# A change to a kernel

A Trainium2 kernel in Tile. Each change is traced through the code before it is run; then its result is given, and at the end why.

## The inputs

From the reference program:

~~~python
D_MODEL = 1024
BATCH = 1
SEQ = 128
DEPTH = 2
DEC_BATCH = 1
DEC_SEQ = 256
PAST_LEN = 128
GRID_W = 64
DN_HEADS = D_MODEL // 128
DN_DK = 128
DN_DV = 128
DN_CHUNK = 64
CONV_K = 3
SC_WIDTH = D_MODEL
ATT_HEADS = D_MODEL // 128
ATT_KV_HEADS = ATT_HEADS // 4
HEAD_DIM = 128
Q_BLOCK = 128
ROPE_THETA = 10000.0
MLP_HIDDEN = 4 * D_MODEL
N_BRANCH = 3
RMS_EPS = 1e-6
IN_SIZES = (DN_HEADS * DN_DK, DN_HEADS * DN_DK, DN_HEADS * DN_DV, DN_HEADS * DN_DV, 2 * DN_HEADS, 2 * DN_HEADS, SC_WIDTH, SC_WIDTH, SC_WIDTH, ATT_HEADS * HEAD_DIM, ATT_KV_HEADS * HEAD_DIM, ATT_KV_HEADS * HEAD_DIM, N_BRANCH * D_MODEL)
IN_TOTAL = sum(IN_SIZES)
kernel_name = "hybrid_flow_prefix_trunk_step"
~~~

The reference program's inputs, by name, type and shape:

~~~text
x_prompt: float32 [1, 128, 1024]
x_sample: float32 [1, 256, 1024]
cache_k: float32 [1, 2, 128, 2, 128]
cache_v: float32 [1, 2, 128, 2, 128]
state_dn: float32 [1, 2, 2, 8, 128, 128]
c: float32 [1, 1024]
c_ctx: float32 [1024]
w_mod: float32 [2, 1024, 6144]
b_mod: float32 [2, 6144]
g_pre_mix: float32 [2, 1024]
g_post_mix: float32 [2, 1024]
g_pre_mlp: float32 [2, 1024]
g_post_mlp: float32 [2, 1024]
w_in: float32 [2, 1024, 11808]
w_conv_dn: float32 [2, 3, 3072]
a_log: float32 [2, 2, 8]
dt_bias: float32 [2, 2, 8]
g_dn_out: float32 [2, 128]
w_conv_sc: float32 [2, 3, 1024]
g_q: float32 [2, 128]
g_k: float32 [2, 128]
w_br_dn: float32 [2, 1024, 1024]
w_br_sc: float32 [2, 1024, 1024]
w_br_att: float32 [2, 1024, 1024]
w_out: float32 [2, 1024, 1024]
w_mlp_up: float32 [2, 1024, 4096]
w_mlp_down: float32 [2, 4096, 1024]
~~~

## The kernel

This version passes the check below. Parts that the changes do not touch are left out, as marked.

~~~python
from contextlib import ExitStack
import numpy as np
import concourse.bass as bass
import concourse.tile as tile
from concourse import mybir
F32 = mybir.dt.float32
F32R = mybir.dt.float32r
AF = mybir.ActivationFunctionType
ALU = mybir.AluOpType
AX = mybir.AxisListType
ADD, SUB, MUL = ALU.add, ALU.subtract, ALU.mult
P = 128
L = 2
H = 8
T = 384
EPS = 1e-6
STREAMS = ((0, 128), (128, 384))
CW = 1088
W_DK, W_DQ, W_DV, W_SB, W_SCG, W_SX, W_MG = 0, 8, 16, 24, 32, 40, 48
W_BRDN, W_BRSC, W_BRATT, W_OUT, W_UP, W_DOWN = 72, 80, 88, 96, 104, 136
NW = 168
RATE_A = 4
SHARE = 3
RATE_B = 2
def build(tc, aps):
    nc = tc.nc
    PE, ACT, DVE, POOL, SP = nc.tensor, nc.scalar, nc.vector, nc.gpsimd, nc.sync
    top = ExitStack()
    const = top.enter_context(tc.tile_pool(name="const", bufs=1))
    wp = top.enter_context(tc.tile_pool(name="wp", bufs=3))
    hp = top.enter_context(tc.tile_pool(name="hp", bufs=1))
    tr = top.enter_context(tc.tile_pool(name="tr", bufs=5))
    sm = top.enter_context(tc.tile_pool(name="sm", bufs=1))
    dram = top.enter_context(tc.tile_pool(name="dram", bufs=2, space=bass.MemoryType.DRAM))
    pmm = top.enter_context(tc.tile_pool(name="pmm", bufs=4, space=bass.MemoryType.PSUM))
    pax = top.enter_context(tc.tile_pool(name="pax", bufs=4, space=bass.MemoryType.PSUM))
    def trt(name="tr"):
        return tr.tile([P, T], F32, tag="tr", name=name)
    def mmtile():
        return pmm.tile([P, 512], F32, tag="mm", name="mm")
    def axtile():
        return pax.tile([P, 512], F32, tag="ax", name="ax")
    ident = const.tile([P, P], F32, name="ident")
    ones = const.tile([P, P], F32, name="ones")
    utri = const.tile([P, P], F32, name="utri")
    ltri = const.tile([P, P], F32, name="ltri")
    sel = const.tile([P, 3, 3], F32, name="sel")
    delta = const.tile([P, 2, 3, 32], F32, name="delta")
    rc = const.tile([P, 2, P], F32, name="rc")
    rs = const.tile([P, 2, P], F32, name="rs")
    mhalf = const.tile([P, 48], F32, name="mhalf")
    xe = const.tile([P, 2, 3, P], F32, name="xe")
    csil = const.tile([P, 8, 32], F32, name="csil")
    bmod = const.tile([P, L, 6, 8], F32, name="bmod")
    gn = const.tile([P, L, 4, 8], F32, name="gn")
    mod = const.tile([P, L, 6, 2, 8], F32, name="mod")
    gpre = const.tile([P, L, 2, 2, 8], F32, name="gpre")
    gpost = const.tile([P, L, 2, 2, 8], F32, name="gpost")
    cdn = const.tile([P, L, 24, 3], F32, name="cdn")
    csc = const.tile([P, L, 8, 3], F32, name="csc")
    gdn = const.tile([P, L], F32, name="gdn")
    gqc = const.tile([P, L], F32, name="gqc")
    alog = const.tile([P, L, 16], F32, name="alog")
    dtb = const.tile([P, L, 16], F32, name="dtb")
    h_hi = [hp.tile([P, T], F32R, tag=f"hh{k}", name=f"hh{k}") for k in range(8)]
    h_lo = [hp.tile([P, T], F32R, tag=f"hl{k}", name=f"hl{k}") for k in range(8)]
    xt = [hp.tile([P, T], F32, tag=f"xt{k}", name=f"xt{k}") for k in range(8)]
    ot = [hp.tile([P, T], F32, tag=f"ot{k}", name=f"ot{k}") for k in range(8)]
    a_hi = [hp.tile([P, T], F32R, tag=f"ah{k}", name=f"ah{k}") for k in range(8)]
    a_lo = [hp.tile([P, T], F32R, tag=f"al{k}", name=f"al{k}") for k in range(8)]
    aacts = list(zip(a_hi, a_lo))
    S = {}
    fetched = {}
    def fetch(key):
        kind = key[0]
        if kind == "w":
            src, n = aps["wf"][key[1], key[2]], 1024
        elif kind == "q":
            src, n = aps["wq"][key[1], key[2], key[3]], 1024
        elif kind == "g":
            src, n = aps["wdg"][key[1], key[2], key[3]], 1024
        elif kind == "k":
            src, n = aps["wkv"][key[1], key[2], key[3]], 1088
        else:
            src, n = aps["wmod"][key[1], key[2], key[3]], 1024
        raw = wp.tile([P, CW], F32, tag="wr", name="wr")
        SP.dma_start(raw[:, :n], src)
        if kind == "m":
            fetched[key] = raw
            return
        hi = wp.tile([P, CW], F32R, tag="wh", name="wh")
        lo = wp.tile([P, CW], F32R, tag="wl", name="wl")
        ACT.copy(hi[:, :n], raw[:, :n])
        S["nw"] = S.get("nw", 0) + 1
        eng = POOL if S["nw"] % SHARE == 0 else DVE
        eng.tensor_tensor(out=lo[:, :n], in0=raw[:, :n], in1=hi[:, :n].bitcast(F32), op=SUB)
        fetched[key] = (hi, lo)
    def rsqrt(src, n, tag):
        y = sm.tile([P, n], F32, tag=tag + "y", name=tag + "y", bufs=2)
        t = sm.tile([P, n], F32, tag=tag + "t", name=tag + "t", bufs=2)
        POOL.tensor_tensor(out=y, in0=src, in1=mhalf[:, :n], op=ALU.pow)
        DVE.tensor_tensor(out=t, in0=y, in1=y, op=MUL)
        DVE.tensor_tensor(out=t, in0=t, in1=src, op=MUL)
        DVE.tensor_scalar(out=t, in0=t, scalar1=-0.5, scalar2=1.5, op0=MUL, op1=ADD)
        DVE.tensor_tensor(out=y, in0=y, in1=t, op=MUL)
        return y
    def stats(src, k, ps):
        sq = trt("sq")
        ACT.activation(out=sq, in_=src, func=AF.Square)
        for t in range(3):
            PE.matmul(ps[:, 0:3], lhsT=sq[:, t * P:(t + 1) * P], rhs=sel[:, t, :],
                      start=k == 0 and t == 0, stop=k == 7 and t == 2)
    def bcast_rsqrt(ps):
        ms = sm.tile([P, 3], F32, tag="n_ms", name="n_ms", bufs=2)
        DVE.tensor_scalar(out=ms, in0=ps[:, 0:3], scalar1=EPS, scalar2=None, op0=ADD)
        y = rsqrt(ms, 3, "n_")
        dg = trt("dg")
        ACT.mul(dg[:, 0:P], ident, y[:, 0:1])
        for t in (1, 2):
            DVE.tensor_scalar(out=dg[:, t * P:(t + 1) * P], in0=ident, scalar1=y[:, t:t + 1], scalar2=None, op0=MUL)
        rb = axtile()
        for t in range(3):
            PE.matmul(rb[:, t * P:(t + 1) * P], lhsT=ones, rhs=dg[:, t * P:(t + 1) * P], start=True, stop=True)
        return rb
    def split(k, src):
        ACT.copy(a_hi[k], src)
        POOL.tensor_tensor(out=a_lo[k], in0=src, in1=a_hi[k].bitcast(F32), op=SUB)
    def fm_mm(ps, w, acts, first=True, last=True):
        hi, lo = w
        for k, (ah, al) in enumerate(acts):
            wh, wl = hi[:, k * P:(k + 1) * P], lo[:, k * P:(k + 1) * P]
            PE.matmul(ps[:, :T], lhsT=wh, rhs=ah, start=first and k == 0, stop=False)
            PE.matmul(ps[:, :T], lhsT=wh, rhs=al, start=False, stop=False)
            PE.matmul(ps[:, :T], lhsT=wl, rhs=ah, start=False, stop=last and k == 7)
    hacts = list(zip(h_hi, h_lo))
    items = []
    threads = []
    done = set()
    def X(fn, *a):
        items.append(((), lambda _: fn(*a)))
    def advance(th, n):
        for _ in range(n):
            try:
                next(th[0])
            except StopIteration:
                threads.remove(th)
                done.add(th[2])
                return False
        return True
    def START(name, rate, gen, *a):
        items.append(((), lambda _: threads.append([gen(*a), rate, name])))
    def JOIN(*names):
        def run(_):
            for name in names:
                while name not in done:
                    for th in list(threads):
                        advance(th, 1)
        items.append(((), run))
    def G(keys, fn):
        items.append((tuple(keys), fn))
    def FM(l, row, acts, evac):
        def run(ch):
            ps = mmtile()
            fm_mm(ps, ch[0], acts)
            evac(ps)
        G([("w", l, row)], run)
    def TM(kind, l, g, n, evac):
        st = {}
        def half(kh):
            def run(ch):
                hi, lo = ch[0]
                if kh == 0:
                    st["ps"] = [mmtile() for _ in range(3)]
                for t in range(3):
                    ps = st["ps"][t]
                    for k in range(4):
                        kk = kh * 4 + k
                        ah = h_hi[kk][:, t * P:(t + 1) * P]
                        al = h_lo[kk][:, t * P:(t + 1) * P]
                        wh, wl = hi[:, k * n:(k + 1) * n], lo[:, k * n:(k + 1) * n]
                        PE.matmul(ps[:, :n], lhsT=ah, rhs=wh, start=kk == 0, stop=False)
                        PE.matmul(ps[:, :n], lhsT=ah, rhs=wl, start=False, stop=False)
                        PE.matmul(ps[:, :n], lhsT=al, rhs=wh, start=False, stop=kk == 7)
                    if kh == 1:
                        evac(t, ps)
            return run
        G([(kind, l, g, 0)], half(0))
        G([(kind, l, g, 1)], half(1))
    def setup():
        SP.dma_start(csil[:, :, 0:2], aps["cond"])
        for t_, n_ in ((sel, "sel"), (ident, "ident"), (bmod, "bmod"), (gn, "gn")):
            SP.dma_start(t_, aps[n_])
        POOL.memset(csil[:, :, 2:32], 0.0)
        POOL.memset(mhalf, -0.5)
        POOL.memset(ones, 1.0)
        POOL.memset(xe, 0.0)
        th = const.tile([P, 8, 2], F32, name="cth")
        cr = const.tile([P, 8, 2], F32, name="craw")
        DVE.tensor_copy(cr, csil[:, :, 0:2])
        ACT.activation(out=th, in_=cr, func=AF.Tanh, scale=0.5)
        DVE.scalar_tensor_tensor(out=th, in0=th, scalar=1.0, in1=cr, op0=ADD, op1=MUL)
        DVE.tensor_scalar(out=csil[:, :, 0:2], in0=th, scalar1=0.5, scalar2=None, op0=MUL)
    def late_consts():
        for t_, n_ in ((utri, "utri"), (ltri, "ltri"), (delta, "delta"), (rc, "rc"), (rs, "rs"), (cdn, "cdn"),
                       (csc, "csc"), (gdn, "gdn"), (gqc, "gqc")):
            SP.dma_start(t_, aps[n_])
        for t_, n_ in ((alog, "alog"), (dtb, "dtb")):
            SP.dma_start(t_, aps[n_].partition_broadcast(P))
    def modpiece(l, piece):
        st = {}
        def run_k(k):
            def run(ch):
                raw = ch[0]
                if k == 0:
                    st["ps"] = axtile()
                for j in range(4):
                    PE.matmul(st["ps"][32 * j:32 * j + 32, :256], lhsT=csil[:, k, :],
                              rhs=raw[:, j * 256:(j + 1) * 256], start=k == 0, stop=k == 7,
                              tile_position=(0, 32 * j))
                if k == 7:
                    done()
            return run
        def done():
            row = trt("modrow")
            ACT.copy(row[:, :256], st["ps"][:, :256])
# ... lines 226 to 230 left out
            for c in range(2):
                DVE.tensor_tensor(out=mod[:, l, piece, c, :].rearrange("p (j b) -> p j b", b=2),
                                  in0=v[:, c], in1=bm, op=ADD)
                i, kind = divmod(piece, 3)
                if kind == 1:
                    DVE.scalar_tensor_tensor(out=gpre[:, l, i, c, :], in0=mod[:, l, piece, c, :], scalar=1.0,
                                             in1=gn[:, l, 2 * i, :], op0=ADD, op1=MUL)
                elif kind == 2:
                    DVE.tensor_tensor(out=gpost[:, l, i, c, :], in0=mod[:, l, piece, c, :],
                                      in1=gn[:, l, 2 * i + 1, :], op=MUL)
        return [([("m", l, piece, k)], run_k(k)) for k in range(8)]
    def make_h(l, i, ps):
        rb = bcast_rsqrt(ps)
        for k in range(8):
            t = trt("ht")
            DVE.tensor_tensor(out=t, in0=rb[:, :T], in1=xt[k], op=MUL)
            for c, (a, b) in enumerate(STREAMS):
                DVE.tensor_scalar(out=t[:, a:b], in0=t[:, a:b], scalar1=gpre[:, l, i, c, k:k + 1],
                                  scalar2=mod[:, l, 3 * i, c, k:k + 1], op0=MUL, op1=ADD)
            ACT.copy(h_hi[k], t)
            POOL.tensor_tensor(out=h_lo[k], in0=t, in1=h_hi[k].bitcast(F32), op=SUB)
    def post_evac(l, i, f, src):
        if f == 0:
            S["ss"] = axtile()
        stats(src, f, S["ss"])
        for c, (a, b) in enumerate(STREAMS):
            DVE.tensor_scalar(out=ot[f][:, a:b], in0=src[:, a:b], scalar1=gpost[:, l, i, c, f:f + 1],
                              scalar2=None, op0=MUL)
    def residual(want_stats):
        rb = bcast_rsqrt(S["ss"])
        ps = axtile() if want_stats else None
        for k in range(8):
            DVE.tensor_tensor(out=ot[k], in0=rb[:, :T], in1=ot[k], op=MUL)
            (DVE if k % 2 else POOL).tensor_tensor(out=xt[k], in0=xt[k], in1=ot[k], op=ADD)
            if want_stats:
                stats(xt[k], k, ps)
        return ps
    def layer(l):
        st = {}
        def pre0():
            for k in range(8):
                SP.dma_start(xt[k], aps["x"][:, k, :])
            ps = S["pre"] = axtile()
            for k in range(8):
                stats(xt[k], k, ps)
        def pre_h():
            if l == 0:
                S["xdram"] = aps["x"]
            else:
                xd = S["xdram"] = dram.tile([P, 8, T], F32, name="xd")
                for k in range(8):
                    SP.dma_start(xd[:, k, :], xt[k])
            make_h(l, 0, S["pre"])
        def open_mixer():
            es = st["es"] = ExitStack()
            mk = lambda n, b=1: es.enter_context(tc.tile_pool(name=n + str(l), bufs=b))
            st["kq"] = mk("kq", 2)
            at = st["at"] = mk("at")
            st["dn"] = mk("dn")
            st["KTp"] = at.tile([P, 2, P], F32, name="KTp")
            st["KTs"] = at.tile([P, 2, T], F32, name="KTs")
            st["V"] = at.tile([P, 4, 2, P], F32, name="V")
            st["cq"] = at.tile([P, 2, P], F32, name="cq")
            st["sq"] = at.tile([P, 2, P], F32, name="sq")
            SP.dma_start(st["KTs"][:, :, 0:P], aps["ckT"][l])
            SP.dma_start(st["V"][:, 3], aps["cv"][l])
            gkb = st["gkb"] = at.tile([P, P], F32, name="gkb")
            SP.dma_start(gkb, aps["gkb"][l].partition_broadcast(P))
            gqb = trt("gqb")
            SP.dma_start(gqb[:, :P], aps["gqb"][l].partition_broadcast(P))
            gq = gqb[:, :P].unsqueeze(1).to_broadcast([P, 2, P])
            POOL.tensor_tensor(out=st["cq"], in0=rc, in1=gq, op=MUL)
            POOL.tensor_tensor(out=st["sq"], in0=rs, in1=gq, op=MUL)
            st["bt"] = sm.tile([P, 2, 8, 3], F32, tag="bt", name="bt")
            st["z"] = sm.tile([P, 2, 8, 3], F32, tag="z", name="z")
        def rope(dst, t1, u):
            d, a, b = (v.rearrange("p n (x h m) -> p n x h m", x=2, h=2) for v in (dst, t1, u))
            for hf in range(2):
                for n in range(dst.shape[1]):
                    DVE.tensor_tensor(out=d[:, n, :, hf], in0=a[:, n, :, hf], in1=b[:, n, :, 1 - hf], op=ADD)
        def evac_k(t, ps):
            at = st["at"]
            ss = at.tile([P, 2], F32, tag="kss", name="kss", bufs=2)
            for kv in range(2):
                junk = trt("junk")
                ACT.activation(out=junk[:, :P], in_=ps[:, kv * P:(kv + 1) * P], func=AF.Square,
                               accum_out=ss[:, kv:kv + 1])
            DVE.tensor_scalar(out=ss, in0=ss, scalar1=1.0 / P, scalar2=EPS, op0=MUL, op1=ADD)
            r = rsqrt(ss, 2, "k_")
# ... lines 320 to 324 left out
            ACT.activation(out=st["bt"][:, :, :, t], in_=ps[:, 256:272].rearrange("p (d h) -> p d h", d=2),
                           func=AF.Tanh, scale=0.5)
            if t == 0:
                SP.dma_start(aps["nk"][l], knv)
                src = knv
            else:
                t1 = trt("kt1")
                u = trt("ku")
                t1v, uv = (v[:, :256].rearrange("p (n d) -> p n d", n=2) for v in (t1, u))
                POOL.tensor_tensor(out=t1v, in0=knv, in1=rc[:, t - 1:t, :].to_broadcast([P, 2, P]), op=MUL)
                DVE.tensor_tensor(out=uv, in0=knv, in1=rs[:, t - 1:t, :].to_broadcast([P, 2, P]), op=MUL)
                rope(knv, t1v, uv)
# ... lines 337 to 341 left out
            if t == 0:
                ACT.mul(st["KTp"], p2, gqc[:, l:l + 1])
            else:
                ACT.copy(st["KTs"][:, :, t * P:(t + 1) * P], p2)
        def evac_v(t, ps):
            ACT.copy(st["V"][:, t], ps[:, :256].rearrange("p (n d) -> p n d", n=2))
            DVE.tensor_tensor(out=st["z"][:, :, :, t], in0=ps[:, 256:272].rearrange("p (d h) -> p d h", d=2),
                              in1=dtb[:, l, :].rearrange("p (d h) -> p d h", d=2), op=ADD)
            if t == 0:
                SP.dma_start(aps["nv"][l], st["V"][:, 0])
        def gates():
            C = lambda n: sm.tile([P, 48], F32, tag=n, name=n)
            z = st["z"].rearrange("p d h t -> p (d h t)")
            bt = st["bt"].rearrange("p d h t -> p (d h t)")
            DVE.tensor_scalar(out=bt, in0=bt, scalar1=1.0, scalar2=None, op0=ADD)
            e, s, w, a = C("ge"), C("gs"), C("gw"), C("ga")
            ACT.activation(out=e, in_=z, func=AF.Abs)
            ACT.activation(out=e, in_=e, func=AF.Exp, scale=-1.0)
            DVE.tensor_scalar(out=s, in0=e, scalar1=2.0, scalar2=None, op0=ADD)
            DVE.reciprocal(out=s, in_=s)
            DVE.tensor_tensor(out=s, in0=s, in1=e, op=MUL)
            DVE.tensor_tensor(out=w, in0=s, in1=s, op=MUL)
            DVE.tensor_scalar(out=a, in0=w, scalar1=1.0 / 17, scalar2=None, op0=MUL)
            for c in (15, 13, 11, 9, 7, 5, 3):
                DVE.scalar_tensor_tensor(out=a, in0=a, scalar=1.0 / c, in1=w, op0=ADD, op1=MUL)
            DVE.scalar_tensor_tensor(out=a, in0=a, scalar=1.0, in1=s, op0=ADD, op1=MUL)
            DVE.tensor_scalar(out=w, in0=z, scalar1=0.0, scalar2=None, op0=ALU.max)
            DVE.scalar_tensor_tensor(out=a, in0=a, scalar=2.0, in1=w, op0=MUL, op1=ADD)
            ea = sm.tile([P, 16], F32, name="gea")
            ACT.activation(out=ea, in_=alog[:, l, :], func=AF.Exp)
            g = sm.tile([P, 16, 3], F32, name="gg")
# ... lines 373 to 391 left out
            scr = dram.tile([48, P], F32, name="scr")
            SP.dma_start(scr, row[:48, :P])
            st["scr"] = scr
        def conv(src, w, dst, c0):
            ACT.mul(dst, src, w[:, 1:2])
            for a, b in STREAMS:
                DVE.scalar_tensor_tensor(out=dst[:, a + 1:b], in0=src[:, a:b - 1], scalar=w[:, 0:1],
                                         in1=dst[:, a + 1:b], op0=MUL, op1=ADD)
                DVE.scalar_tensor_tensor(out=dst[:, a:b - 1], in0=src[:, a + 1:b], scalar=w[:, 2:3],
                                         in1=dst[:, a:b - 1], op0=MUL, op1=ADD)
        def evac_qkv(h, which):
            def run(ps):
# ... lines 404 to 408 left out
                if which < 2:
                    d = kq.tile([P, T], F32, tag="QT" if which == 0 else "KT", name="QK")
# ... lines 411 to 416 left out
                if which < 2:
                    ss = kq.tile([P, 3], F32, tag="ssq" if which == 0 else "ssk", name="ss")
# ... lines 419 to 424 left out
                if which > 0:
                    tok = kq.tile([P, 3, P], F32, tag="Kt" if which == 1 else "Vt", name="tok")
# ... lines 427 to 429 left out
        def evac_dg(g):
            def run(t, ps):
                kq = st["kq"]
                if t == 0:
                    st["sg", g] = kq.tile([P, 3, 256], F32, tag="sg", name="sg", bufs=1)
                th = trt("gth")
                ACT.activation(out=th[:, :256], in_=ps[:, :256], func=AF.Tanh, scale=0.5)
                DVE.scalar_tensor_tensor(out=st["sg", g][:, t, :], in0=th[:, :256], scalar=1.0, in1=ps[:, :256],
                                         op0=ADD, op1=MUL)
            return run
        sel3 = lambda v, h: v.rearrange("p (d h t) -> p d h t", d=2, h=8)[:, :, h, :]
        def rows(h):
            return st["scr"].rearrange("(d h t) f -> d h t f", d=2, h=8)[:, h]
        def delta_a(h):
# ... lines 444 to 446 left out
            W = lambda n, s, b=1: dn.tile([P] + s, F32, tag=n, name=n, bufs=b)
            KT, QT, ssk = st["KT", h], st["QT", h], st["ssk", h]
            gc, egc, bt = sel3(st["gc"], h), sel3(st["egc"], h), st["bt"][:, :, h, :]
            E = W("E", [2, 3, P], 2)
# ... lines 451 to 477 left out
            M = W("M", [2, 3, P])
# ... lines 479 to 516 left out
        def delta_b(h):
            dn = st["dn"]
            W = lambda n, s, b=1: dn.tile([P] + s, F32, tag=n, name=n, bufs=b)
# ... lines 520 to 536 left out
            NT = W("NT", [2, 3, P])
# ... lines 538 to 565 left out
            def kstate(probs, Sx):
                pk = axtile()
                for j, (d, t) in enumerate(probs):
                    PE.matmul(pk[:, j * P:(j + 1) * P], lhsT=KT[:, t * P:(t + 1) * P], rhs=Sx[:, d, :],
                              start=True, stop=True)
                for j, (d, t) in enumerate(probs):
                    DVE.scalar_tensor_tensor(out=R[:, d, t, :], in0=pk[:, j * P:(j + 1) * P],
                                             scalar=cS[:, d, t:t + 1], in1=R[:, d, t, :], op0=MUL, op1=ADD)
# ... lines 574 to 627 left out
        def evac_q(g):
            def run(t, ps):
                at = st["at"]
                if t == 0:
                    st["qss", g] = at.tile([P, 3, 2], F32, tag="qss", name="qss", bufs=2)
# ... lines 633 to 654 left out
        def attn_scale(g):
            at = st["at"]
            ss = st["qss", g].rearrange("p t n -> p (t n)")
            ms = at.tile([P, 6], F32, tag="qms", name="qms", bufs=2)
            DVE.tensor_scalar(out=ms, in0=ss, scalar1=1.0 / P, scalar2=EPS, op0=MUL, op1=ADD)
            r = rsqrt(ms, 6, "q_")
            sc = at.tile([P, 3, 2], F32, tag="qsc", name="qsc", bufs=2)
            DVE.tensor_scalar(out=sc.rearrange("p t n -> p (t n)"), in0=r, scalar1=P ** -0.5, scalar2=None, op0=MUL)
            st["qsc", g] = sc
        def attn():
            for h in range(8):
                while ("qsc", h // 2) not in st:
                    yield
                yield from attn_head(h)
        def attn_head(h):
# ... lines 670 to 672 left out
            PT = at.tile([P, 3, 256], F32, tag="PT", name="PT")
            PT0 = at.tile([P, P], F32, tag="PT0", name="PT0")
            mx = at.tile([P, 3], F32, tag="mx", name="mx", bufs=2)
            smx = at.tile([P, 3], F32, tag="smx", name="smx", bufs=2)
            for t in range(3):
# ... lines 678 to 684 left out
                p = at.tile([P, T], F32, tag="p", name="p", bufs=2)
# ... lines 686 to 705 left out
        def evac_sc(f, which):
            def run(ps):
                kq = st["kq"]
                if which == 0:
                    c = st["scx"] = kq.tile([P, T], F32, tag="scx", name="scx", bufs=1)
                    ACT.copy(c, ps[:, :T])
                elif which == 1:
                    p = trt("scp")
                    DVE.tensor_tensor(out=p, in0=ps[:, :T], in1=st["scx"], op=MUL)
                    c = st["scc"] = kq.tile([P, T], F32, tag="scc", name="scc", bufs=1)
# ... lines 716 to 721 left out
        def evac_mg(f, keep=False):
            def run(ps):
                kq = st["kq"]
                th = st["gth", f] = xt[f] if keep else kq.tile([P, T], F32, tag="mg", name="mgth", bufs=2)
                ACT.activation(out=th, in_=ps[:, :T], func=AF.Tanh, scale=0.5)
            return run
        def evac_y(f, first):
            def run(ps):
                th, mix = st["gth", f], xt[f]
                if first:
                    DVE.scalar_tensor_tensor(out=mix, in0=th, scalar=1.0, in1=ps[:, :T], op0=ADD, op1=MUL)
                else:
                    DVE.scalar_tensor_tensor(out=th, in0=th, scalar=1.0, in1=ps[:, :T], op0=ADD, op1=MUL)
                    POOL.tensor_tensor(out=mix, in0=mix, in1=th, op=ADD)
            return run
        def split_mix(f):
            DVE.tensor_scalar(out=xt[f], in0=xt[f], scalar1=0.5, scalar2=None, op0=MUL)
            split(f, xt[f])
        if l == 0:
            X(setup)
            X(pre0)
            items.extend(modpiece(0, 1) + modpiece(0, 0))
            X(late_consts)
        X(pre_h)
# ... lines 746 to 749 left out
        def qkv(h):
            FM(l, W_DK + h, hacts, evac_qkv(h, 1))
            FM(l, W_DQ + h, hacts, evac_qkv(h, 0))
            FM(l, W_DV + h, hacts, evac_qkv(h, 2))
        def merge(f, wrow, br, first):
            if not first:
                FM(l, W_MG + 8 * br + f, hacts, evac_mg(f))
            FM(l, wrow + f, aacts, evac_y(f, first))
        def scf(f):
            FM(l, W_SCG + f, hacts, evac_sc(f, 0))
            FM(l, W_SX + f, hacts, evac_sc(f, 1))
            FM(l, W_SB + f, hacts, evac_sc(f, 2))
        def qgroup(g):
            TM("q", l, g, 256, evac_q(g))
            X(attn_scale, g)
        qkv(0)
        START(("at", l), 4, attn)
        fills = [(2, lambda g=g: qgroup(g)) for g in range(4)]
        fills += [(1, lambda f=f: FM(l, W_MG + 16 + f, hacts, evac_mg(f, True))) for f in range(8)]
        fills.append((0, lambda: JOIN(("at", l))))
        fills += [(1, lambda f=f: merge(f, W_BRATT, 2, True)) for f in range(8)]
        fills += [(3, lambda f=f: scf(f)) for f in range(8)]
        fills += [(2, lambda f=f: merge(f, W_BRSC, 1, False)) for f in range(8)]
        total = sum(c for c, _ in fills) + 21 + 8
        used, fi = 0, 0
        for h in range(9):
# ... lines 776 to 779 left out
            if h % 2 == 1:
                used += 2
                TM("g", l, h // 2, 256, evac_dg(h // 2))
            while fi < len(fills) and (used + 3 < total * (h + 1) / 8.6 or h == 8):
                used += fills[fi][0]
                fills[fi][1]()
# ... lines 786 to 794 left out
        for f in range(8):
            X(lambda f=f: split(f, ot[f]))
        m2 = list(spread)
        def more(n):
            for _ in range(min(n, len(m2))):
                items.append(m2.pop(0))
        for f in range(8):
            merge(f, W_BRDN, 0, False)
            more(2)
        for f in range(8):
            X(split_mix, f)
        def reload_x():
            for k in range(8):
                SP.dma_start(xt[k], S["xdram"][:, k, :])
        X(reload_x)
        for f in range(8):
            FM(l, W_OUT + f, aacts, lambda ps, f=f: post_evac(l, 0, f, ps[:, :T]))
            more(1)
        def open_mlp():
            st["es"].close()
            es = st["es2"] = ExitStack()
            mp = es.enter_context(tc.tile_pool(name=f"mlp{l}", bufs=1))
            st["u"] = list(aacts) + [(mp.tile([P, T], F32R, tag=f"uh{k}", name=f"uh{k}"),
                                      mp.tile([P, T], F32R, tag=f"ul{k}", name=f"ul{k}")) for k in range(8)]
        def mid():
            make_h(l, 1, residual(True))
        X(mid)
        X(open_mlp)
        m2 = modpiece(l, 5)
        if l + 1 < L:
            m2 += modpiece(l + 1, 1) + modpiece(l + 1, 0)
        def evac_up(k):
            def run(ps):
                r, u = trt("relu"), trt("u2")
                ACT.activation(out=r, in_=ps[:, :T], func=AF.Relu)
                DVE.tensor_tensor(out=u, in0=ps[:, :T], in1=r, op=MUL)
                hi, lo = st["u"][k]
                ACT.copy(hi, u)
                POOL.tensor_tensor(out=lo, in0=u, in1=hi.bitcast(F32), op=SUB)
            return run
        def down(m, hf):
            w = W_DOWN + 4 * m + 2 * hf
            box = {}
            def run(j):
                def go(ch):
                    if j == 0:
                        box["ps"] = mmtile()
                    ps = box["ps"]
                    fm_mm(ps, ch[0], st["u"][8 * j:8 * j + 8], j == 0, j == 1)
                    if j == 1:
                        if hf == 0:
                            ACT.copy(ot[m], ps[:, :T])
                        else:
                            DVE.tensor_tensor(out=ot[m], in0=ps[:, :T], in1=ot[m], op=ADD)
                            post_evac(l, 1, m, ot[m])
                return go
            for j in range(2):
                G([("w", l, w + j)], run(j))
        for hf in range(2):
            for k in range(16):
                FM(l, W_UP + 16 * hf + k, hacts, evac_up(k))
                more(1)
            for m in range(8):
                down(m, hf)
        def end():
            st["es2"].close()
            if l + 1 < L:
                S["pre"] = residual(True)
            else:
                residual(False)
                for k in range(8):
                    SP.dma_start(aps["y"][:, k, :], xt[k])
        X(end)
    for l in range(L):
        layer(l)
    order = [key for keys, _ in items for key in keys]
    nxt = used = 0
    ahead = 2
    for keys, fn in items:
        used += len(keys)
        while nxt < min(len(order), used + ahead):
            fetch(order[nxt])
            nxt += 1
        fn([fetched.pop(k) for k in keys])
        if keys:
            for th in list(threads):
                advance(th, th[1])
    top.close()
def constants():
    i = np.arange(P)
    c = {"ident": np.eye(P, dtype=np.float32)}
    c["utri"] = (i[:, None] <= i[None, :]).astype(np.float32)
    c["ltri"] = (i[:, None] >= i[None, :]).astype(np.float32)
    sel = np.zeros((P, 3, 3), np.float32)
    for t in range(3):
        sel[:, t, t] = 1.0 / 1024
    c["sel"] = sel
    delta = np.zeros((P, 2, 3, 32), np.float32)
    for p in range(P):
        delta[p, 0, :, p % 32] = 1.0
        delta[p, 1, :, 31 - p % 32] = 1.0
    c["delta"] = delta
    freqs = np.float32(10000.0) ** (-np.arange(32, dtype=np.float32) / np.float32(32))
    tok = np.arange(256)
    row, col = (tok // 64).astype(np.float32), (tok % 64).astype(np.float32)
    rc = np.zeros((256, 2, 2, 32), np.float32)
    rs = np.zeros((256, 2, 2, 32), np.float32)
    for x, v in enumerate((row, col)):
        ang = v[:, None] * freqs
        rc[:, x] = np.cos(ang)[:, None, :]
        rs[:, x, 0] = np.sin(ang)
        rs[:, x, 1] = -np.sin(ang)
    c["rc"] = rc.reshape(2, P, P).transpose(1, 0, 2)
    c["rs"] = rs.reshape(2, P, P).transpose(1, 0, 2)
    return c
def layout(d):
    a = {k: np.asarray(v) for k, v in d.items()}
    o = constants()
    x = np.concatenate([a["x_prompt"][0], a["x_sample"][0]], 0)
# ... lines 914 to 933 left out
    def fm(m):
        return m.reshape(L, 8, P, -1, P).transpose(0, 3, 2, 1, 4).reshape(L, -1, P, 1024)
    def tm(m, n):
        return m.reshape(L, 2, 4, P, -1, n).transpose(0, 4, 1, 3, 2, 5).reshape(L, -1, 2, P, 4 * n)
    dn = a["w_mlp_down"].reshape(L, 4, 8, P, 8, P).transpose(0, 4, 1, 3, 2, 5).reshape(L, 32, P, 1024)
    o["wf"] = np.concatenate([fm(v) for v in (dk, dq, dv, sb, scg, sx, mg, a["w_br_dn"], a["w_br_sc"], a["w_br_att"],
                                              a["w_out"], a["w_mlp_up"])] + [dn], axis=1)
    o["wq"] = tm(aq, 256)
    o["wdg"] = tm(dg, 256)
    o["wkv"] = tm(np.concatenate([ak, db, av, da], axis=2), 272)
    return {k: np.ascontiguousarray(v, dtype=v.dtype) for k, v in o.items()}
OUTS = {"y": (P, 8, T), "nk": (L, P, 2, P), "nv": (L, P, 2, P), "ns": (L, 8, P, 2, P)}
def kernel(**inputs):
    import concourse.bacc as bacc
    from concourse.bass_utils import run_bass_kernel_spmd
    nc = bacc.Bacc("TRN2", target_bir_lowering=False, num_devices=1)
    arrays = {f"in_{k}": v for k, v in layout(inputs).items()}
    aps = {k[3:]: nc.dram_tensor(k, v.shape, mybir.dt.from_np(v.dtype), kind="ExternalInput").ap()
           for k, v in arrays.items()}
    for k, s in OUTS.items():
        aps[k] = nc.dram_tensor(f"out_{k}", s, F32, kind="ExternalOutput").ap()
# ... lines 955 to 957 left out
    y = r["out_y"].transpose(2, 1, 0).reshape(T, 1024)
    return (y[:P].reshape(1, P, 1024), y[P:].reshape(1, 256, 1024),
            r["out_nk"].reshape(1, L, P, 2, P), r["out_nv"].reshape(1, L, P, 2, P),
            np.ascontiguousarray(r["out_ns"].transpose(0, 3, 1, 2, 4)).reshape(1, L, 2, 8, P, P))
~~~

## The check

Each version is built for the chip and then run in the instruction-level simulator with its race detector on. The run must end, and the outputs must be finite and agree with the reference within bounds. A version can fail by a data race, a semaphore race, a deadlock, NaN or inf, wrong values, a read of memory that it has not written, or a refusal by the build. The simulator fills memory that was never written with NaN and refuses most reads of bytes that still belong to an earlier tile. Tile gives a tile its slot at its first write; tiles of one tag take their slots in the order in which the code first writes them, while other ready work may be reordered; a deadlock over slots is found when the kernel is built. The race detector takes semaphore waits and drains, with what follows from them, as order. Queue order serves between TensorE's matmuls and transposes, except in the row-tile case below; on another engine it does not order a compute instruction's write after an earlier compute instruction's read, whatever the distance. It also counts as data races, when nothing orders them, two engines on one PSUM bank and 32-partition quadrant, reads included; two matmuls from different row tiles of one tiling mode into one bank and quadrant; and two Pool instructions in which different Q7 cores both read or both write the same 16 partitions, the cores being counted from each operand's start partition. A wait on an engine's compute instruction covers its earlier compute instructions. Most reads of SBUF or PSUM bytes last written under another tensor's name are refused, padding included.

## Change 1, to the kernel above

~~~diff
--- before.py
+++ after.py
@@ -22,18 +22,247 @@
 RATE_A = 4
 SHARE = 3
 RATE_B = 2
+class Op:
+    __slots__ = ("i", "eng", "call", "a", "k", "cls", "cost", "deps", "outs", "need", "tiles", "prio", "left", "ready",
+                 "start", "end", "kind", "ins")
+PSUM_TAGS = ("mm", "ax")
+DRAM_TAGS = ("scr", "xd")
+class Recorder:
+    def __init__(self):
+        self.ops, self.cls = [], "bg"
+        self.tag, self.cap = {}, {}
+        self.acc, self.masks, self.uses = {}, {}, {}
+    def region(self, ap):
+        if self.tag[ap.tensor.name] in DRAM_TAGS:
+            return 0, 1, 1
+        key = (tuple(map(tuple, ap.ap)), ap.offset)
+        if key not in self.masks:
+            (ps, pn), rest = key[0][0], key[0][1:]
+            p0, f0 = divmod(ap.offset, ps) if ps else (0, ap.offset)
+            offs = [f0]
+            for st, n in rest:
+                offs = [o + st * j for o in offs for j in range(n)] if st else offs
+            m = 0
+            for o in offs:
+                m |= 1 << o
+            self.masks[key] = (p0, p0 + pn, m)
+        return self.masks[key]
+    def record(self, eng, real, method, a, k):
+        op = Op()
+        op.i, op.eng, op.call, op.a, op.k, op.cls = len(self.ops), eng, getattr(real, method), a, k, self.cls
+        isap = lambda v: type(v).__name__ == "AP"
+        outs, ins = [], []
+        for j, v in enumerate(a):
+            if isap(v):
+                (outs if j == 0 and "out" not in k else ins).append(v)
+        for n, v in k.items():
+            if isap(v):
+                (outs if n in ("out", "accum_out") else ins).append(v)
+        op.kind = method
+        op.deps, op.need, op.tiles = {}, [], set()
+        op.cost = cost(op, method, outs, ins, self.tag)
+        op.outs = [v.tensor.name for v in outs]
+        op.ins = [v.tensor.name for v in ins]
+        for v, w in [(v, 0) for v in ins] + [(v, 1) for v in outs]:
+            name = v.tensor.name
+            if name.startswith("in_") or name.startswith("out_"):
+                continue
+            if name not in self.acc:
+                assert w, (name, method)
+                self.acc[name], self.uses[name] = [], 0
+                op.need.append(name)
+            if name not in op.tiles:
+                op.tiles.add(name)
+                self.uses[name] += 1
+            p0, p1, m = self.region(v)
+            ps = self.tag[name] in PSUM_TAGS
+            keep = []
+            for o, q0, q1, mm, ww in self.acc[name]:
+                hit = (w or ww) and o is not op and (
+                    (p0 < q1 and q0 < p1 and m & mm) or (ps and o.eng != eng))
+                if hit:
+                    true = ww and not w
+                    op.deps[o] = op.deps.get(o, False) or true or (ww and eng == "PE" and False)
+                if not (hit and w and p0 <= q0 and q1 <= p1 and not (mm & ~m)):
+                    keep.append((o, q0, q1, mm, ww))
+            keep.append((op, p0, p1, m, w))
+            self.acc[name] = keep
+        self.ops.append(op)
+        return op
+class Pool:
+    def __init__(self, rec, tc, es, name, bufs=1, **k):
+        self.rec, self.bufs = rec, bufs
+        self.pool = es.enter_context(tc.tile_pool(name=name, bufs=bufs, **k))
+    def tile(self, shape, dt, tag=None, name=None, bufs=None):
+        tag, bufs = tag or name, bufs or self.bufs
+        t = self.pool.tile(shape, dt, tag=tag, name=name, bufs=bufs)
+        self.rec.tag[t.tensor.name] = tag
+        assert self.rec.cap.setdefault(tag, bufs) == bufs, tag
+        return t
+class Eng:
+    def __init__(self, rec, name, real):
+        self.rec, self.name, self.real = rec, name, real
+    def __getattr__(self, method):
+        return lambda *a, **k: self.rec.record(self.name, self.real, method, a, k)
+def size(ap):
+    n = 1
+    for _, c in ap.ap[1:]:
+        n *= c
+    return n
+def cost(op, method, outs, ins, tag):
+    n = max(size(v) for v in outs[:1] + ins)
+    ps = any(tag.get(v.tensor.name) in PSUM_TAGS for v in outs + ins)
+    if op.eng == "PE":
+        n = size(outs[0])
+        fast = outs and ins[0].dtype == F32R and n >= 256
+        if "tile_position" in op.k:
+            return n * 4 / 2.4 / 4 + 12
+        return n * (1 if fast else 4) / 2.4 + 2
+    if op.eng == "ACT":
+        c = 51 + n * 0.833 + (0 if ps else 42)
+        if any(type(op.k.get(x)).__name__ == "AP" for x in ("bias", "scale")) or method == "mul":
+            c += 93
+        return c + (95 if "accum_out" in op.k else 0)
+    if op.eng == "DVE":
+        fast = method in ("tensor_scalar", "tensor_copy") and not ps
+        c = 69 + n * 1.042 * (0.5 if fast else 1)
+        if method in ("tensor_scalar", "scalar_tensor_tensor") and len(ins) > (1 if method == "tensor_scalar" else 2):
+            c += 58
+        return c
+    if op.eng == "POOL":
+        if method == "memset":
+            return 35 + n * 0.833
+        if method == "affine_select":
+            return 160 + n * 0.83
+        if method == "tensor_copy":
+            return 120 + n * 3.34
+        return (150 + n * 2.1) if op.k.get("op") != ALU.pow else 640 + 100 * n
+    nb = n * outs[0].shape[0] * 4
+    return max(60.0, nb / 360.0)
+LAT = {"PE": 140.0, "ACT": 140.0, "DVE": 130.0, "POOL": 130.0, "SP": 1900.0}
+CROSS = 60.0
+def schedule(rec, par):
+    import heapq
+    ops = rec.ops
+    users = [[] for _ in ops]
+    for o in ops:
+        o.left = len(o.deps) + len(o.need)
+        o.ready = 0.0
+        o.prio = o.i - par["off"].get((o.eng, o.cls), 0)
+        for d in o.deps:
+            users[d.i].append(o)
+    uses = dict(rec.uses)
+    relt = {}
+    queue = {}
+    for o in ops:
+        for t in o.need:
+            queue.setdefault(rec.tag[t], []).append((o, t))
+    for q in queue.values():
+        q.reverse()
+    free = {tg: [0.0] * rec.cap[tg] for tg in queue}
+    engs = ("PE", "ACT", "DVE", "POOL", "SP")
+    now = {e: 0.0 for e in engs}
+    avail = {e: [] for e in engs}
+    future = {e: [] for e in engs}
+    dma = 0.0
+    hw = 0.0
+    def enable(o):
+        heapq.heappush(future[o.eng], (o.ready, o.prio, o.i))
+    def grant(tg):
+        q, f = queue[tg], free[tg]
+        while q and f:
+            t = heapq.heappop(f)
+            o, _ = q.pop()
+            o.ready = max(o.ready, t)
+            o.left -= 1
+            if o.left == 0:
+                enable(o)
+    for o in ops:
+        if o.left == 0:
+            enable(o)
+    for tg in list(queue):
+        grant(tg)
+    done = 0
+    order = []
+    while done < len(ops):
+        best = None
+        for e in engs:
+            t = now[e]
+            while future[e] and future[e][0][0] <= t:
+                r, p, i = heapq.heappop(future[e])
+                heapq.heappush(avail[e], (p, i))
+            if avail[e]:
+                c = (t, e)
+            elif future[e]:
+                c = (future[e][0][0], e)
+            else:
+                continue
+            if best is None or c < best:
+                best = c
+        assert best is not None, "nothing can be scheduled"
+        t, e = best
+        if not avail[e]:
+            now[e] = t
+            while future[e] and future[e][0][0] <= t:
+                r, p, i = heapq.heappop(future[e])
+                heapq.heappush(avail[e], (p, i))
+        p, i = heapq.heappop(avail[e])
+        o = ops[i]
+        o.start = t
+        if e == "SP":
+            now[e] = max(t + 50, hw)
+            hw = max(t, hw) + 450
+            dma = max(dma, hw + 1100) + o.cost
+            o.end = dma
+        else:
+            o.end = now[e] = t + o.cost
+        order.append(o)
+        done += 1
+        for u in users[i]:
+            raw = u.deps[o]
+            if u.eng == e:
+                r = o.start if not raw else (o.end + (LAT[e] if e != "PE" else 0) if raw else o.end)
+                if e == "SP":
+                    r = o.end + LAT[e] if raw else o.start
+            else:
+                r = o.end + LAT[e] + CROSS
+                if u.eng == "PE":
+                    r += par["margin"] if u.cls == "bg" else par["gmargin"]
+            u.ready = max(u.ready, r)
+            u.left -= 1
+            if u.left == 0:
+                enable(u)
+        for n in o.tiles:
+            relt[n] = max(relt.get(n, 0.0), o.end + LAT[e] + (CROSS if e != "SP" else 0))
+            uses[n] -= 1
+            if uses[n] == 0 and rec.tag[n] in free:
+                tg = rec.tag[n]
+                heapq.heappush(free[tg], relt[n])
+                grant(tg)
+    order.sort(key=lambda o: (o.start, o.i))
+    return order
+PAR = {"off": {("PE", "gemm"): -1500, ("ACT", "w"): 300, ("DVE", "w"): 300, ("SP", "w"): 300}, "margin": 300.0, "gmargin": 0.0}
+def run_schedule(rec):
+    order = schedule(rec, PAR)
+    print("PREDICTED", max(o.end for o in order) / 1e3, "ops", len(order))
+    return order
 def build(tc, aps):
     nc = tc.nc
-    PE, ACT, DVE, POOL, SP = nc.tensor, nc.scalar, nc.vector, nc.gpsimd, nc.sync
+    rec = Recorder()
+    PE, ACT, DVE, POOL, SP = (Eng(rec, n, r) for n, r in (
+        ("PE", nc.tensor), ("ACT", nc.scalar), ("DVE", nc.vector), ("POOL", nc.gpsimd), ("SP", nc.sync)))
     top = ExitStack()
-    const = top.enter_context(tc.tile_pool(name="const", bufs=1))
-    wp = top.enter_context(tc.tile_pool(name="wp", bufs=3))
-    hp = top.enter_context(tc.tile_pool(name="hp", bufs=1))
-    tr = top.enter_context(tc.tile_pool(name="tr", bufs=5))
-    sm = top.enter_context(tc.tile_pool(name="sm", bufs=1))
-    dram = top.enter_context(tc.tile_pool(name="dram", bufs=2, space=bass.MemoryType.DRAM))
-    pmm = top.enter_context(tc.tile_pool(name="pmm", bufs=4, space=bass.MemoryType.PSUM))
-    pax = top.enter_context(tc.tile_pool(name="pax", bufs=4, space=bass.MemoryType.PSUM))
+    const = Pool(rec, tc, top, "const", bufs=1)
+    wp = Pool(rec, tc, top, "wp", bufs=3)
+    hp = Pool(rec, tc, top, "hp", bufs=1)
+    tr = Pool(rec, tc, top, "tr", bufs=5)
+    sm = Pool(rec, tc, top, "sm", bufs=1)
+    dram = Pool(rec, tc, top, "dram", bufs=2, space=bass.MemoryType.DRAM)
+    kqp = Pool(rec, tc, top, "kq", bufs=2)
+    atp = Pool(rec, tc, top, "at")
+    dnp = Pool(rec, tc, top, "dn")
+    pmm = Pool(rec, tc, top, "pmm", bufs=4, space=bass.MemoryType.PSUM)
+    pax = Pool(rec, tc, top, "pax", bufs=4, space=bass.MemoryType.PSUM)
     def trt(name="tr"):
         return tr.tile([P, T], F32, tag="tr", name=name)
     def mmtile():
@@ -72,6 +301,10 @@
     S = {}
     fetched = {}
     def fetch(key):
+        rec.cls = "w"
+        fetch_(key)
+        rec.cls = "bg"
+    def fetch_(key):
         kind = key[0]
         if kind == "w":
             src, n = aps["wf"][key[1], key[2]], 1024
@@ -91,9 +324,7 @@
         hi = wp.tile([P, CW], F32R, tag="wh", name="wh")
         lo = wp.tile([P, CW], F32R, tag="wl", name="wl")
         ACT.copy(hi[:, :n], raw[:, :n])
-        S["nw"] = S.get("nw", 0) + 1
-        eng = POOL if S["nw"] % SHARE == 0 else DVE
-        eng.tensor_tensor(out=lo[:, :n], in0=raw[:, :n], in1=hi[:, :n].bitcast(F32), op=SUB)
+        DVE.tensor_tensor(out=lo[:, :n], in0=raw[:, :n], in1=hi[:, :n].bitcast(F32), op=SUB)
         fetched[key] = (hi, lo)
     def rsqrt(src, n, tag):
         y = sm.tile([P, n], F32, tag=tag + "y", name=tag + "y", bufs=2)
@@ -127,11 +358,13 @@
         POOL.tensor_tensor(out=a_lo[k], in0=src, in1=a_hi[k].bitcast(F32), op=SUB)
     def fm_mm(ps, w, acts, first=True, last=True):
         hi, lo = w
+        rec.cls = "gemm"
         for k, (ah, al) in enumerate(acts):
             wh, wl = hi[:, k * P:(k + 1) * P], lo[:, k * P:(k + 1) * P]
             PE.matmul(ps[:, :T], lhsT=wh, rhs=ah, start=first and k == 0, stop=False)
             PE.matmul(ps[:, :T], lhsT=wh, rhs=al, start=False, stop=False)
             PE.matmul(ps[:, :T], lhsT=wl, rhs=ah, start=False, stop=last and k == 7)
+        rec.cls = "bg"
     hacts = list(zip(h_hi, h_lo))
     items = []
     threads = []
@@ -173,6 +406,7 @@
                     st["ps"] = [mmtile() for _ in range(3)]
                 for t in range(3):
                     ps = st["ps"][t]
+                    rec.cls = "gemm"
                     for k in range(4):
                         kk = kh * 4 + k
                         ah = h_hi[kk][:, t * P:(t + 1) * P]
@@ -181,6 +415,7 @@
                         PE.matmul(ps[:, :n], lhsT=ah, rhs=wh, start=kk == 0, stop=False)
                         PE.matmul(ps[:, :n], lhsT=ah, rhs=wl, start=False, stop=False)
                         PE.matmul(ps[:, :n], lhsT=al, rhs=wh, start=False, stop=kk == 7)
+                    rec.cls = "bg"
                     if kh == 1:
                         evac(t, ps)
             return run
@@ -282,11 +517,8 @@
                     SP.dma_start(xd[:, k, :], xt[k])
             make_h(l, 0, S["pre"])
         def open_mixer():
-            es = st["es"] = ExitStack()
-            mk = lambda n, b=1: es.enter_context(tc.tile_pool(name=n + str(l), bufs=b))
-            st["kq"] = mk("kq", 2)
-            at = st["at"] = mk("at")
-            st["dn"] = mk("dn")
+            st["kq"], st["at"], st["dn"] = kqp, atp, dnp
+            at = atp
             st["KTp"] = at.tile([P, 2, P], F32, name="KTp")
             st["KTs"] = at.tile([P, 2, T], F32, name="KTs")
             st["V"] = at.tile([P, 4, 2, P], F32, name="V")
@@ -811,11 +1043,9 @@
             FM(l, W_OUT + f, aacts, lambda ps, f=f: post_evac(l, 0, f, ps[:, :T]))
             more(1)
         def open_mlp():
-            st["es"].close()
-            es = st["es2"] = ExitStack()
-            mp = es.enter_context(tc.tile_pool(name=f"mlp{l}", bufs=1))
-            st["u"] = list(aacts) + [(mp.tile([P, T], F32R, tag=f"uh{k}", name=f"uh{k}"),
-                                      mp.tile([P, T], F32R, tag=f"ul{k}", name=f"ul{k}")) for k in range(8)]
+            u = [(atp if tg == "PT" else dnp).tile([P, 2, T], F32R, tag=tg, name=f"u{k}", bufs=2 if tg == "E" else 1)
+                 for k, tg in enumerate(("E", "E", "M", "R", "Rp", "Y", "NT", "PT"))]
+            st["u"] = list(aacts) + [(t[:, 0], t[:, 1]) for t in u]
         def mid():
             make_h(l, 1, residual(True))
         X(mid)
@@ -857,7 +1087,6 @@
             for m in range(8):
                 down(m, hf)
         def end():
-            st["es2"].close()
             if l + 1 < L:
                 S["pre"] = residual(True)
             else:
@@ -879,6 +1108,10 @@
         if keys:
             for th in list(threads):
                 advance(th, th[1])
+    order = run_schedule(rec)
+    with tc.manual_schedule():
+        for o in order:
+            o.call(*o.a, **o.k)
     top.close()
 def constants():
     i = np.arange(P)
~~~

### Trace

1. Hunks in order.
 - New classes `Op`, `Recorder`, `Pool`, `Eng`, with `cost` and `schedule`. They record calls, derive dependencies per tensor name, and model slots per tag (`cap`, `free`).
 - `build`: the five engines become `Eng` proxies. All pools are opened once, including `kqp`, `atp` and `dnp`.
 - `fetch`: class "w". The POOL share of the `lo` subtraction goes to DVE, with the same operands.
 - `fm_mm` and `TM`: only `rec.cls` changes.
 - `open_mixer`: uses the global pools for both layers.
 - `open_mlp`: the 16 tiles `uh/ul` become 8 tiles `[P, 2, T]` in tags E, E, M, R, Rp, Y, NT, PT.
 - `end`: the pool close is gone.
 - The end of `build`: `run_schedule(rec)`, then replay under `tc.manual_schedule()`.

2. Who orders the hardware after this? Replay calls `o.call(*o.a, **o.k)` on real engine methods inside the tile context, so semaphores still come from tracking the replayed order. The recorder adds no waits of its own. A missed recorder edge would therefore change meaning (wrong value or early read). A read-read pair on one PSUM bank gets no recorder edge of its own, because `hit` needs `w or ww`. That at most leaves their order free, since both are still seen at replay.

3. Are operands classified correctly? For `PE.matmul(ps, lhsT=, rhs=)`, `j == 0 and "out" not in k` gives the output. `ACT.mul(dst, src, w)` has dst as output and two inputs. `activation(out=, in_=, accum_out=)` has two outputs. In `tensor_scalar(... scalar1=AP)` the scalar is an input. `memset(csil[...], 0.0)` has one output and no inputs, so `outs[:1] + ins` is not empty. In `SP.dma_start(raw, src)` the source name begins with `in_`, so it is skipped; these tensors are never written. `out_` tensors are only written, in disjoint pieces. `dict.get` in `cost` tolerates names outside `self.tag`.

4. Is `region` exact? For `ht[:, 128:384]` of a `[P, 384]` tile: ap `[[384,128],[1,256]]`, offset 128, so p0 = 0 and f0 = 128, with bits 128..383. For `st["ps"][32j:...]`, with row 512 and j = 3: offset 96·512, so p0 = 96 and p1 = 128. A zero step from `to_broadcast` leaves `offs` as it is. `bitcast(F32)` keeps 4-byte elements. The cache key lacks the tensor name, but the result depends only on pattern and offset, so sharing it is harmless. `st["bt"][:, :, :, t]` steps by 3 and gives disjoint masks for t = 0, 1, 2, while the whole-tile read in `gates` overlaps all three.

5. Does pruning lose an edge? An old entry is dropped only if the new access is a write that covers it and has an edge to it. A later access overlapping the old bytes also overlaps the new write, where `ww` is 1, so it hits. For an op that reads and writes the same tile (`DVE.tensor_tensor(out=t, in0=t, ...)`), the input entry is kept because `o is not op` makes `hit` false, and the output entry prunes the older ones. Within a PSUM tile, accesses of different engines with a write among them hit whatever the columns. DRAM `xd` uses the single mask 1: eight writes chain, and the read in `reload_x` hits the last, so it is emitted after all eight.

6. Does emission respect the edges? The final sort is by `(start, i)`. A cross-engine successor is ready at `o.end + LAT + CROSS`, later than `o.start`. For a same-engine WAR or WAW, ready is `o.start`, but the engine is held until `t + cost`. On SP, `now` is at least `t + 50`. Every successor starts strictly later, so the sort cannot invert an edge.

7. Could matmul groups be broken by reordering? `FM`: 24 matmuls on `ps[:, :T]`, same region, each with an edge to the one before. `TM`: three tiles, each its own bank, 12 matmuls per half, chained. `stats`: always columns 0:3, 24 in a chain. `modpiece`: four chains on disjoint 32-partition strips. The Trainium skill's PSUM page states that `first_mm` clears bits over the bank times the written quadrants, so a strip's start leaves the other strips alone. `bcast_rsqrt` and `kstate` use start and stop together in separate columns, so nothing accumulates that could be cleared. A tile in which one column block accumulates while another starts would be unprotected, since disjoint columns on PE get no edge. Such groups could only lie in `delta_a`, `delta_b`, `solve` or `attn_head`, which are left out; nothing printed shows one.

8. Slots. `queue` holds first writers in program order, and `grant` hands slots out in that order. A slot returns only when `uses[n]` reaches 0, at `relt`, past the end of the last use. For "tr" with 5 slots, tiles 1 to 5 are granted at time 0, and tile 6 needs one fully used. In emission order, written-and-unfinished tiles never exceed granted ones, so never exceed 5. Two granted tiles may be first written in swapped order; that does not raise the live count.

9. Can the list scheduler stick at `assert best is not None`? Take the earliest unscheduled op in program order. Its dependencies are done, and the tiles ahead of it in its tag queue have been granted, since their first writers already ran. It needs one slot that program order also needs. Weight tags: `ahead = 2` plus the current key gives 3 live, and `wp` has 3. `TM` holds 3 of 4 "mm" tiles over two items. "ax" is likewise consumed in code order.

10. The MLP tiles. `E` appears twice with `bufs=2`, and `W("E", ..., 2)` agrees with `cap`. `M` and `NT` are `W` tiles with the default bufs 1, matching; `PT` is `[P, 3, 256]` with bufs 1. Sizes: 2·384 = 768 floats, 2·3·128 = 768, 3·256 = 768. So slots do not grow. The declarations of R, Rp and Y are in unseen lines, though `R[:, d, t, :]` fits the same shape. Who writes the halves? `evac_up(k)` for k = 8..15 copies `hi` and subtracts into `lo`, before `down` reads `st["u"][8:16]`. In hf = 1 the rewrites overlap the recorded reads and wait. Layer 1's first `E` queues after layer 0's u tiles, which end with the last `down`. No u tile waits on a mixer tile that is still needed: `delta_b` and `attn` are recorded before `open_mlp`.

11. Space: `mlp` held 16·1536 = 24576 bytes, formerly alternating with the mixer pools. Now the mixer pools stay and mlp adds nothing, so the peak does not grow. The KTs, V and cq tags with bufs 1 are shared by the layers; layer 1's wait for layer 0's last reads, all earlier in program order.

12. `Pool.tile` keys `cap` by tag across pools. A shared tag with different bufs would trip the assertion. Among printed names, `at` "sq" has one user because `trt("sq")` carries tag "tr"; `KT`, `QT`, `sg`, `mg`, `scx`, `qss` and `mx` each have one pool. Equal bufs in two pools would be modelled with fewer slots.

13. DVE for every `lo`: SBUF F32 inputs from partition 0 into F32R, the form already used for two of three tiles. Both inputs start in one quadrant.

14. Weighing. No printed line gives a missed edge, a stuck slot or an illegal operand. The riskiest new access is the MLP's write into the mixer tags E, M, NT and PT. It is closed by `if uses[n] == 0 and rec.tag[n] in free`, together with the replay order. The residue is column-disjoint accumulation in unseen PE code (wrong values) and tag collisions there (refusal). The forecast is that the version passes.

Verdict before the run: it passes the check (chance of passing: 79 in 100).

### Result

The version deadlocked.

~~~text
DeadlockException: Deadlock detected!
Tile wr_613 (needed by I-5348, InstDMACopy from kernel.py::1114) is waiting for a slot of tag 'wr' (without tag= or offset=, a tile's tag is its name) of pool 'wp' (bufs=3); all of that tag's slots are held by wr_547, wr_575, wr_601.
Tile ax_592 (needed by I-5286, InstMatmult from kernel.py::1114) is waiting for a slot of tag 'ax' (without tag= or offset=, a tile's tag is its name) of pool 'pax' (bufs=4); all of that tag's slots are held by ax_573, ax_574, ax_591, ax_599.
If the tiles on a line above must be live at the same time, raise bufs= for their tag or give some of them another tag.
  line 1188, in kernel: with tile.TileContext(nc) as tc:
~~~

## Trying a fix

On `ax`, `ax_592` waits behind `ax_573`, `ax_574`, `ax_591`, `ax_599`: five tiles for `bufs=4`. On `wr`, `wr_613` waits behind `wr_547`, `wr_575`, `wr_601`; likely a consequence, as operations behind the blocked matmul keep raw tiles alive. `schedule` gates only the op holding `op.need`, the first recorded writer. A write to other bytes gets no edge to it, since `hit` needs `m & mm` and overlapping partitions. In `modpiece`, strip j=1 at k=0 can precede strip j=0, which alone waits for `grant`; `rb`, `pk` and the DVE blocks of `dg` are alike. The replay then writes a tile before its modelled grant, a fifth live one. The change's `op.need.append(name)` sets this off. Every later access needs an edge to the first writer; one place in `record` serves every tag.

~~~diff
--- before.py
+++ after.py
@@ -33,4 +33,5 @@
         self.tag, self.cap = {}, {}
         self.acc, self.masks, self.uses = {}, {}, {}
+        self.first = {}
     def region(self, ap):
         if self.tag[ap.tensor.name] in DRAM_TAGS:
@@ -72,4 +73,7 @@
                 self.acc[name], self.uses[name] = [], 0
                 op.need.append(name)
+                self.first[name] = op
+            elif self.first[name] is not op:
+                op.deps.setdefault(self.first[name], False)
             if name not in op.tiles:
                 op.tiles.add(name)
~~~

No access can now start before the op that received the slot, so written and unfinished tiles stay within each tag's count in the replay. The new edges all point back in program order, so they add no cycle, and strict start times preserve them in the sort. The remaining risk is a fault hidden so far: left-out TensorE groups that accumulate in disjoint columns of one bank may still be interleaved and give wrong values. A pass is more likely than not. Chance of passing: 77 in 100.

The patched version stopped with an error in the simulator.

~~~text
RuntimeError: I-5774: start=True matmul into ax_654 clears the has_written bits of its PSUM bank on partitions 0-127 while an accumulation group is still open there (no stop=True yet): that group's next start=False matmul would overwrite its partial sums instead of accumulating
~~~

### A second try, on top of the first

The first fault is gone: the build found slots for every tile, and the run reached the simulator. A second fault that it hid now shows. At I-5774 a `start=True` matmul into `ax_654` clears bits on partitions 0-127 while another group in that bank is open. A tile holds 512 floats, one bank, but `hit` gives two TensorE writes an edge only where `m & mm` is nonzero; `ps and o.eng != eng` excludes one engine. Groups in separate column blocks are therefore independent, and `schedule` may put one block's start between another's start and stop. The groups concerned likely stand in left-out lines. A repair can keep TensorE accesses to one PSUM tile in recorded order, which the original code relied on; the `hit` condition does this for all tiles.

~~~diff
--- before.py
+++ after.py
@@ -84,5 +84,5 @@
             for o, q0, q1, mm, ww in self.acc[name]:
                 hit = (w or ww) and o is not op and (
-                    (p0 < q1 and q0 < p1 and m & mm) or (ps and o.eng != eng))
+                    (p0 < q1 and q0 < p1 and m & mm) or (ps and (o.eng != eng or eng == "PE")))
                 if hit:
                     true = ww and not w
~~~

All matmuls into one PSUM tile now keep the order of the code, so each group closes before the next starts in its bank and quadrant, provided that the code wrote them so, as the passing kernel suggests. Different tiles that are live at the same time occupy different banks and stay free to interleave. The edges point backward and add no tiles, so slots stay safe. A further hidden fault, such as a race or a stale value in left-out code, remains possible but less likely. Chance of passing: 85 in 100.

The patched version passed the check.

The last run confirms that both edges together pass the check; neither failure returned, though the patched version was not run on a chip. The patch cures both faults. The condition on `eng == "PE"` orders more than needed: the `modpiece` strips lie in different quadrants, and their free interleaving in the model is given up. Where the open group stood was a guess at left-out lines, and the deadlock message does not show which tile was written before its modelled grant; `modpiece`, `rb`, `pk` and `dg` are places where the printed code allows it. The first try's "A write to other bytes gets no edge to it" is too wide: on a PSUM tile, a write from another engine gets one.

## Why change 1 failed

Tile gives a tile its slot at its first write in the replayed order, so the op gated by `grant` has to precede all other accesses. Before the change, Tile's own scheduler allotted slots while it ordered the writes.

The second rule is the Trainium skill's, on its PSUM page: a `first_mm` matmul clears the bits of the whole bank in the quadrants it writes, other columns included. A group still open there then overwrites its partial sum.

On a chip. The build stops while the instructions are being ordered, so no program exists and nothing reaches a chip.

The trace in hindsight. Step 8 went wrong. It said "In emission order, written-and-unfinished tiles never exceed granted ones", which assumes that the op holding `need` is emitted before every other writer of its tile. No edge was checked for that. Step 7 had the contrary fact in hand, "four chains on disjoint 32-partition strips", and used it only to judge accumulation bits.

Step 8's own example tag was ungated as well: in `bcast_rsqrt`, ACT writes `dg[:, 0:P]` and DVE writes the other two blocks with no edge between them.

Step 9 asked only whether the list scheduler's `assert` could fire. That tests the model against itself, not the replayed order against Tile's slots.

Step 2 took a missed edge to mean only a "wrong value or early read"; here it cost a deadlock. Step 14's "No printed line gives a missed edge, a stuck slot or an illegal operand" was false, since `modpiece` and `bcast_rsqrt` are both printed.

Steps 7 and 14 named column-disjoint accumulation on PE as a residue. The run of the first try showed that it was real, and the patched version closes it. A missing edge that is harmless only if left-out code has no such group deserved a heavier weight in the forecast.

To carry over. When a hand-written scheduler models tile slots and replays its order under manual scheduling, check that every writer of a tile, including those on disjoint columns or partitions, is ordered after the one op that waits for the slot. Check also that no `start=True` matmul can fall inside a group still open in the same PSUM bank and quadrant, even on disjoint columns.
